# A change to a kernel

A Trainium2 kernel in raw Bass. Each change is traced through the code before it is run; then its result is given, and at the end why.

## The inputs

From the reference program:

~~~python
D_MODEL = 1024
BATCH = 1
SEQ = 512
DEPTH = 1
N_META = 16
BLOCK_Q = 128
EPS = 1e-6
NEG_INF = -1e30
SSM_WIDTH = D_MODEL // 2
SSM_GROUP = 16
SSM_GROUPS = SSM_WIDTH // SSM_GROUP
SSM_STATE = 64
DT_MIN = 1e-3
DT_MAX = 1e-1
ATT_HEADS = 4
QK_DIM = 64
V_DIM = 2 * QK_DIM
ATT_WIDTH = ATT_HEADS * V_DIM
QK_COLS = ATT_HEADS * 2 * QK_DIM
IN_COLS = SSM_WIDTH + 2 * QK_COLS + ATT_WIDTH + 2 * D_MODEL
SPLITS = (SSM_WIDTH,
          SSM_WIDTH + QK_COLS,
          SSM_WIDTH + 2 * QK_COLS,
          SSM_WIDTH + 2 * QK_COLS + ATT_WIDTH,
          SSM_WIDTH + 2 * QK_COLS + ATT_WIDTH + D_MODEL)
D_FF = ((8 * D_MODEL // 3 + 127) // 128) * 128
CONV_W = 3
DEPTH_2 = 2
GLA_HEADS = 4
GLA_DK = D_MODEL // 2 // GLA_HEADS
GLA_DV = D_MODEL // GLA_HEADS
GLA_GATE_RANK = 16
GLA_TAU = 16.0
GLA_CHUNK = 64
NSA_HEADS = 16
NSA_GROUPS = 4
NSA_HPG = NSA_HEADS // NSA_GROUPS
NSA_HEAD_DIM = D_MODEL // NSA_HEADS
CMP_BLOCK = 32
CMP_STRIDE = 16
CMP_HIDDEN = 256
SLC_BLOCK = 64
def setup_inputs(seed=0):
    out = dict(first_inputs(seed))
    for name, value in second_inputs(seed + 1).items():
        if name != "x":
            out[name + "_2"] = value
    return out
def setup_inputs(seed=0):
    import zlib
    import numpy as np
    out = dict(_drawn_inputs(seed))
    spreads = {}
    factors = {'ssm_a_re': 200.0,
     'ssm_glu_b': 8.0,
     'conv_b': 3.193,
     'gla_norm_g_2': 3.464,
     'nsa_cmp_pe_2': 3.792,
     'ssm_a_im': 10.739,
     'ssm_log_dt': 2.73,
     'ssm_b_re': 11.721,
     'ssm_b_im': 19.061,
     'ssm_c_re': 11.363,
     'ssm_c_im': 14.065}
    for name, (base, spread) in spreads.items():
        noise = np.random.default_rng([zlib.crc32(name.encode()), seed]).standard_normal(out[name].shape)
        drawn = base * np.exp(spread * noise) if base else spread * noise
        out[name] = __import__('jax').numpy.asarray(drawn.astype(out[name].dtype))
    for name, factor in factors.items():
        out[name] = (out[name] * factor).astype(out[name].dtype)
    return out
~~~

## The kernel

This version passes the check below. Parts that the changes do not touch are left out, as marked.

~~~python
from contextlib import ExitStack, contextmanager
import math
import numpy as np
import concourse.bass as bass
from concourse import mybir
F32 = mybir.dt.float32
I32 = mybir.dt.int32
U32 = mybir.dt.uint32
ALU = mybir.AluOpType
ACT = mybir.ActivationFunctionType
AX = mybir.AxisListType
P = 128
D = 1024
KD = D // P
SEQ = 512
META = 16
T1 = SEQ + META
HALF = T1 // 2
TT = SEQ // P
EPS = 1e-6
LN_EPS = 1e-5
# ... lines 22 to 29 left out
GH = 4
NH = 16
NG = 4
NCMP = 31
# ... lines 34 to 39 stand in the diff
    eye = np.eye(P, dtype=np.float32)
    c["ident"] = eye
    half = np.zeros((P, P), np.float32)
    half[:64, :64] = half[64:, 64:] = 1 / 64
    c["mean64"] = half
# ... lines 45 to 71 left out
    s["cos"], s["sin"] = rope(np.arange(SEQ))
    s["coscmp"], s["sincmp"] = rope(end)
    swap = np.zeros((P, P), np.float32)
    for b in (0, 64):
        for k in range(8):
# ... lines 77 to 86 stand in the diff
        for n in names:
            w = d[n].shape[1]
            out[n] = (at, at + w)
            at += w
# ... lines 91 to 98 left out
        ins.then_inc(self.sem, 1)
        self.eng.wait_ge(self.sem, self.n)
class Weights:
    def __init__(self, ring, landed, used):
# ... lines 103 to 108 stand in the diff
        self.total[n % RING] += 16 * len(parts)
        self.target.append(self.total[n % RING])
        return n
    def slot(self, n):
        return self.ring[:, n % RING, :]
    def retire(self, n, ins):
        ins.then_inc(self.used, 1)
        self.n_used += 1
        self.free[n] = (self.used, self.n_used)
    def retired_by(self, n, sem, value):
        self.free[n] = (sem, value)
# ... lines 120 to 129 stand in the diff
def slab_view(k, w):
    return lambda s: s[:, 0:k * w].rearrange("p (k w) -> p k w", k=k)
def tile_of(v, r=P):
    return v[0:r]
TILES1 = [(P, t, META + P * t) for t in range(TT)] + [(META, TT, 0)]
TILES2 = [(P, t, P * t) for t in range(TT)]
HALVES = ((0, HALF), (HALF, T1))
class Program:
    def __init__(self, nc, A, places1, places2, root):
        self.nc, self.A, self.p1, self.p2, self.root, self.stage_sems = nc, A, places1, places2, root, []
        self.ps = root.enter_context(nc.psum_tensor("ps", [P, 8, 512], F32))
# ... lines 141 to 150 stand in the diff
            yield ctx
    def recycle_semaphores(self):
# ... lines 153 to 158 stand in the diff
        return s
    def sems(self, tag, *names):
        return [self.sem(f"{tag}_{x}") for x in names]
    def sb(self, ctx, name, shape, dt=F32):
        return ctx.enter_context(self.nc.sbuf_tensor(name, shape, dt))
    def const(self, which, name):
        a, b = (self.p1 if which == 1 else self.p2)[name]
        return self.A[f"const{which}"][:, a:b]
    def fm_slabs(self, w, c0, n, width=256):
        k = w.shape[0] // P
        return [self.W.add((slab_view(k, width), w[:, c0 + i * width:c0 + (i + 1) * width]
                            .rearrange("(k p) w -> p k w", p=P))) for i in range(n)]
    def tm_slabs(self, w, c0=0):
        return [self.W.add((slab_view(2, D), w[i * 256:(i + 1) * 256, c0:c0 + D]
                            .rearrange("(k p) w -> p k w", p=P))) for i in range(w.shape[0] // 256)]
    def cmp_slabs(self, w):
        return [self.W.add(*[(lambda s, h=h: s[64 * h:64 * h + 64, :].rearrange("p (k w) -> p k w", k=8),
# ... lines 176 to 191 stand in the diff
        self.n_glu = self.fm_slabs(A["ssm_glu_w"][0], 0, 1, 512)
        self.n_so, self.n_ao = [], []
        for i in range(2):
            self.n_so += self.fm_slabs(A["w_ssm_out"][0], i * 512, 1, 512)
            self.n_ao += self.fm_slabs(A["w_att_out"][0], i * 512, 1, 512)
# ... lines 197 to 208 left out
        self.n_moe = [self.moe_slabs(0)]
# ... lines 210 to 217 left out
    def fm_product(self, slab, kt, w, col, rhs, spans, done, m=P):
        v = slab_view(kt, w)(self.W.slot(slab))
        for bank, a, b in spans:
            for k in range(kt):
                ins = self.nc.tensor.matmul(self.ps[0:m, bank, 0:b - a], v[:, k, col:col + m], rhs(k, a, b),
                                            start=(k == 0), stop=(k == kt - 1))
        ins.then_inc(done, 1)
        return ins
    def tm_product(self, pe, slabs, lhsT, done, before=0, bank_free=None):
        n = 2 * len(slabs)
        for i, s in enumerate(slabs):
            self.W.arrived(pe, s)
            v = slab_view(2, D)(self.W.slot(s))
            for kk in range(2):
                k = 2 * i + kk
                for t in range(TT):
# ... lines 234 to 239 left out
                    if k == n - 1:
                        ins.then_inc(done, 1)
# ... lines 242 to 245 left out
    def norm_stage(self, tag, tiles, src, dst, dstT, kind, gam, bet, eps, loads=(), to_dram=None):
        nc, ps, W = self.nc, self.ps, self.W
        with self.new_stage() as ctx:
# ... lines 249 to 253 left out
            loaded, epsset, centred, rs, normed, turned, evac, dve_own, act_own = self.sems(
# ... lines 255 to 257 left out
            def _(act):
# ... lines 259 to 274 left out
                for i, (r, t, c0) in enumerate(tiles):
                    for hf in range(2):
                        act.wait_ge(turned, 2 * i + hf + 1)
                        v = ps[:, (2 * i + hf) % 8, :].rearrange("p (k c) -> p k c", k=4)[:, :, 0:r]
                        nc.scalar.copy(dstT[:, 4 * hf:4 * hf + 4, c0:c0 + r], v).then_inc(evac, 1)
# ... lines 280 to 324 left out
            def _(sp):
                W.send(sp)
                if to_dram is not None:
                    for i, (r, t, c0) in enumerate(tiles):
                        sp.wait_ge(normed, i + 1)
                        sp.dma_start(to_dram[t * P:(t + 1) * P, :], dst[:, t, :]).then_inc(self.out_stored, 16)
                    sp.wait_ge(self.out_stored, 16 * n)
    def s5_prepare(self, m, first_loads):
        nc, ps, W, A = self.nc, self.ps, self.W, self.A
        with self.new_stage() as ctx:
            ident = self.ident
# ... lines 336 to 343 left out
            loaded, par, padded, turned, sin_in, sin_out, own = self.sems(
# ... lines 345 to 362 left out
            def _(act):
                for to, frm in loads:
                    act.dma_start(to, frm).then_inc(loaded, 16)
                act.wait_ge(sin_in, 1)
                nc.scalar.activation(v["sn"], v["r"], ACT.Sin).then_inc(sin_out, 1)
                nc.scalar.activation(v["sh"], v["r"], ACT.Sin, scale=0.5).then_inc(sin_out, 1)
                for i in range(4):
                    act.wait_ge(turned, i + 1)
                    nc.scalar.copy(m["s5m"][:, i, :, :], ps[:, i, :].rearrange("p (t c) -> p t c", t=4))
            @block.vector
            def _(dve):
# ... lines 374 to 379 left out
                def reduce_by(x, parts):
                    src = x
                    for c in parts:
                        link(V.scalar_tensor_tensor(v["r"], v["kf"], -c, src, ALU.mult, ALU.add))
                        src = v["r"]
# ... lines 385 to 444 left out
            def _(pe):
                pe.wait_ge(loaded, 16 * (len(loads) + len(first_loads)))
                pe.wait_ge(padded, 1)
                for i in range(4):
                    for t in range(4):
                        src = bpad[:, i, 4 * t:4 * t + 4].rearrange("p j g c -> p (j g c)") if i < 2 else \
                            cpad[:, i - 2, t].rearrange("p g c -> p (g c)")
                        ins = nc.tensor.transpose(ps[:, i, t * P:(t + 1) * P], src, ident[:])
                    ins.then_inc(turned, 1)
            @block.sync
            def _(sp):
                for to, frm in first_loads:
                    sp.dma_start(to, frm).then_inc(loaded, 16)
                sp.wait_ge(loaded, 16 * (len(loads) + len(first_loads)))
                W.send(sp)
    def project_and_s5(self, m):
        nc, ps, W = self.nc, self.ps, self.W
# ... lines 462 to 565 left out
            def _(sp):
                W.send(sp)
    def qk_norm_stage(self, m):
        nc, ps, W, A = self.nc, self.ps, self.W, self.A
# ... lines 570 to 656 left out
            def _(sp):
                W.send(sp)
    def diff_attention(self, m):
        nc, ps, W = self.nc, self.ps, self.W
        units = [(hd, i) for hd in range(H1) for i in range(TT + 1)]
# ... lines 662 to 772 left out
            def _(sp):
                W.send(sp)
    def mix_stage(self, m):
        nc, ps, W, A = self.nc, self.ps, self.W, self.A
# ... lines 777 to 906 left out
            def _(sp):
                W.send(sp)
    def ffn_stage(self, hT, gT):
        nc, ps, W, A, h = self.nc, self.ps, self.W, self.A, self.h
# ... lines 911 to 985 left out
            def _(sp):
                W.send(sp)
    def first_block(self, stop=None):
        A, sb = self.A, self.sb
        with ExitStack() as ctx:
            m = {"hT": sb(ctx, "hT", [P, KD, T1]), "s5m": sb(ctx, "s5m", [P, 4, 4, P]),
                 "pw": sb(ctx, "pw", [P, 3, PAIRS, SC]), "dcol": sb(ctx, "dcol", [P, 4])}
            with ExitStack() as mid:
                m["qkvT"] = sb(mid, "qkvT", [P, 16, T1])
                m["gateT"] = sb(mid, "gateT", [P, 16, T1])
# ... lines 996 to 1021 left out
    def gla_project(self, m):
        nc, ps, W, A = self.nc, self.ps, self.W, self.A
        with self.new_stage() as ctx:
            sb = self.sb
            xT, qd, kn, kt = m["xT"], m["qd"], m["kn"], m["kt"]
# ... lines 1027 to 1031 left out
            X, mn, e = (sb(ctx, n, [P, GH, SEQ]) for n in ("gl_x", "gl_mn", "gl_e"))
# ... lines 1033 to 1093 left out
            def _(dve):
# ... lines 1095 to 1103 left out
                for hd in range(GH):
# ... lines 1105 to 1110 left out
                    V.tensor_tensor(mn[:, hd].rearrange("p (n t) -> p n t", t=64), c3,
                                    c3[:, :, 63:64].broadcast_to([P, 8, 64]), ALU.subtract).then_inc(dd_done, 1)
                dve.wait_ge(qk_out, 8)
                for hd in range(GH):
                    dve.wait_ge(eb_done, 2 * hd + 2)
                    V.tensor_copy(m["dec"][:, hd, :], e[:, hd].rearrange("p (n t) -> p n t", t=64)[:, :, 63]).then_inc(own, 1)
                    V.scalar_tensor_tensor(qd[:, hd], qd[:, hd], float(P) ** -0.5, e[:, hd], ALU.mult, ALU.mult).then_inc(own, 1)
# ... lines 1118 to 1123 left out
            def _(sp):
                W.send(sp)
    def gla_chunks(self, m):
        nc, ps, W = self.nc, self.ps, self.W
        with self.new_stage() as ctx:
# ... lines 1129 to 1134 left out
            loaded, zeroed, kt_done, kt_out, s_done, s_out, kv_done, st_done, o_done, o_out = self.sems(
                "gc", "loaded", "zeroed", "kt_done", "kt_out", "s_done", "s_out", "kv_done", "st_done", "o_done", "o_out")
            units = [(n, hd) for n in range(8) for hd in range(GH)]
            N = len(units)
            block = ctx.enter_context(nc.Block())
            def rows(n):
                return slice(64 * (n % 2), 64 * (n % 2) + 64)
            @block.tensor
            def _(pe):
# ... lines 1144 to 1148 left out
                for it in range(N + 2):
                    if it < N:
                        n, hd = units[it]
                        c = slice(64 * n, 64 * n + 64)
                        if it >= 2:
                            pe.wait_ge(s_out, it - 1)
# ... lines 1155 to 1162 left out
                    if u >= 0:
                        n, hd = units[u]
                        pe.wait_ge(s_out, u + 1)
# ... lines 1166 to 1176 left out
            def _(act):
                act.dma_start(mask[:], self.const(2, "glamask")).then_inc(loaded, 16)
                for t in range(TT):
                    act.wait_ge(kt_done, t + 1)
                    nc.scalar.copy(ktok[:, t, :], ps[:, t, :]).then_inc(kt_out, 1)
                for t in range(TT):
                    for hd in range(GH):
                        act.wait_ge(o_done, GH * (2 * t + 1) + hd + 1)
                        nc.scalar.copy(o[:, t, 256 * hd:256 * hd + 256], ps[:, 2 + hd, 0:256])\
                            .then_inc(o_out, 1)
            @block.vector
            def _(dve):
                V = nc.vector
                V.memset(S[:], 0.0).then_inc(zeroed, 1)
                dve.wait_ge(zeroed, 1)
                dve.wait_ge(loaded, 16)
                for it in range(N):
# ... lines 1194 to 1197 left out
                    V.copy_predicated(S[rows(n), it % 4, :], mask[rows(n), :].bitcast(U32), ps[rows(n), it % 2, 0:64])\
                        .then_inc(s_out, 1)
# ... lines 1200 to 1210 left out
            def _(sp):
                W.send(sp)
    def gla_out(self, m):
        nc, ps, W, A, h = self.nc, self.ps, self.W, self.A, self.h
        with self.new_stage() as ctx:
# ... lines 1216 to 1221 left out
            loaded, start, rs, o_ready, turned, t_out, y_done, y_out, own, actown = self.sems(
# ... lines 1223 to 1225 left out
            def _(pe):
                for t in range(TT):
                    pe.wait_ge(o_ready, t + 1)
                    for k in range(KD):
                        ins = nc.tensor.transpose(ps[:, 2 * t + k // 4, (k % 4) * P:(k % 4) * P + P], o[:, t, k * P:(k + 1) * P],
                                                  self.ident[:])
                    ins.then_inc(turned, 1)
                pe.wait_ge(t_out, TT)
                self.tm_product(pe, self.n_go, lambda k, t: oT[:, k, P * t:P * (t + 1)], y_done)
            @block.scalar
            def _(act):
                act.dma_start(gn[:], A["gla_norm_g_2"][0].partition_broadcast(P)).then_inc(loaded, 16)
# ... lines 1238 to 1245 left out
                for t in range(TT):
                    act.wait_ge(turned, t + 1)
                    nc.scalar.copy(oT[:, :, P * t:P * (t + 1)],
                                   ps[:, 2 * t:2 * t + 2, :].rearrange("p b (k c) -> p (b k) c", k=4)).then_inc(t_out, 1)
            @block.vector
            def _(dve):
                link = Chain(dve, own)
                V = nc.vector
                V.memset(eps[:], LN_EPS).then_inc(start, 1)
# ... lines 1255 to 1261 left out
                for t in range(TT):
                    dve.wait_ge(y_done, t + 1)
                    x = h[:, t, :].rearrange("p (a c) -> p a c", a=2)
                    V.scalar_tensor_tensor(x, x, ALPHA, ps[:, 2 * t:2 * t + 2, :], ALU.mult, ALU.add).then_inc(y_out, 1)
# ... lines 1266 to 1272 stand in the diff
            wr = sb(ctx, tag + "_wr", [P, KD, NE])
# ... lines 1274 to 1291 stand in the diff
                pe.wait_ge(loaded, 16 * len(loads))
                for t in range(TT):
                    for k in range(KD):
# ... lines 1295 to 1343 stand in the diff
                V = nc.vector
                def rank(dst, x, n, below):
                    link(V.memset(beats[:, :, 0:n, :], 0.0))
                    for c in range(4):
                        for a, b, op in ((0, c, ALU.is_gt), (c + 1, 4, ALU.is_ge)):
                            if a < b:
                                link(V.tensor_tensor(beats[:, c, 0:n, a:b], x[:, :, c:c + 1].broadcast_to([P, n, b - a]),
                                                     x[:, :, a:b], op))
                    for c in range(1, 4):
# ... lines 1353 to 1359 stand in the diff
                rank(by4(sel), by4(biased), 16, 2.0)
# ... lines 1361 to 1404 stand in the diff
                m = {"xT": xT, "qd": sb(gl, "qd", [P, GH, SEQ]), "kn": sb(gl, "kn", [P, GH, SEQ]),
                     "kt": sb(gl, "kt", [P, GH, SEQ]), "v": sb(gl, "gv", [P, TT, D]), "r": sb(gl, "gr", [P, TT, D]),
                     "dec": sb(gl, "dec", [P, GH, 8])}
                self.gla_project(m)
                m["o"] = sb(gl, "go", [P, TT, D])
                self.gla_chunks(m)
# ... lines 1411 to 1421 stand in the diff
            self.norm_stage("l1", TILES2, h, h, xT, "ln", g, b, LN_EPS, loads=ln_loads(0, 1))
            self.nsa(xT)
            if stop == "nsa":
# ... lines 1425 to 1431 stand in the diff
        with ExitStack() as ctx:
            m = {"xT": xT, "qT": sb(ctx, "nqT", [P, KD, SEQ]), "kd": sb(ctx, "nkd", [P, 2, NG, SEQ]),
                 "vsw": sb(ctx, "nvsw", [P, TT, 512]), "gates": sb(ctx, "ngates", [P, TT, 48]),
# ... lines 1435 to 1441 left out
    def nsa_project(self, m):
        nc, ps, W, A = self.nc, self.ps, self.W, self.A
        with self.new_stage() as ctx:
            sb = self.sb
            xT, kd = m["xT"], m["kd"]
            raw = sb(ctx, "np_raw", [P, 2, SEQ])
            t2 = sb(ctx, "np_t2", [P, 2, SEQ])
# ... lines 1449 to 1452 left out
            loaded, pr_done, raw_out, sw_done, rope_done, kc_out, v_done, v_out, g_done, g_out, dup, own, cosd = self.sems(
# ... lines 1454 to 1466 left out
            def _(pe):
# ... lines 1468 to 1510 left out
                ins.then_inc(g_done, 1)
                W.retired_by(self.n_gate, g_done, 1)
            @block.scalar
            def _(act):
                for to, frm in loads:
                    act.dma_start(to, frm).then_inc(loaded, 16)
                for it, (kind, n, i, what) in enumerate(tiles):
                    if kind == "rope":
# ... lines 1519 to 1523 left out
                        nc.scalar.copy(raw[:, r % 2], ps[:, it % 4, :]).then_inc(raw_out, 1)
                for t in range(TT):
                    act.wait_ge(v_done, t + 1)
                    nc.scalar.copy(m["vsw"][:, t, :], ps[:, (6 + t) % 8, :]).then_inc(v_out, 1)
                act.wait_ge(g_done, 1)
# ... lines 1529 to 1531 left out
            def _(dve):
# ... lines 1533 to 1536 left out
                for it, (kind, n, i, what) in enumerate(tiles):
                    if kind == "flat":
                        dve.wait_ge(pr_done, it + 1)
                        src = ps[:, it % 4, :].rearrange("p (n t) -> p n t", t=16)
# ... lines 1541 to 1554 left out
                    V.scalar_tensor_tensor(t2[:, 0], raw[:, s], scale, cos[:], ALU.mult, ALU.mult).then_inc(cosd, 1)
# ... lines 1556 to 1558 left out
                    if what[0] == "q":
                        V.tensor_tensor(m["qT"][:, what[1], :], t2[:, 0], t2[:, 1], ALU.add).then_inc(rope_done, 1)
# ... lines 1561 to 1573 left out
            def _(sp):
                W.send(sp)
                for j in range(2):
                    for i in range(2):
                        sp.wait_ge(rope_done, 8 + 2 * j + i + 1)
                        for g in range(2):
                            a, b = slice(64 * g, 64 * g + 64), slice(64 - 64 * g, 128 - 64 * g)
                            sp.dma_start(kd[b, j, 2 * i + g, :], kd[a, j, 2 * i + g, :]).then_inc(dup, 16)
                sp.wait_ge(dup, 16 * 8)
    def nsa_compress(self, m):
        nc, ps, W, A = self.nc, self.ps, self.W, self.A
        with self.new_stage() as ctx:
# ... lines 1586 to 1591 left out
            t1 = sb(ctx, "cm_t1", [P, 2 * C2])
            cs = sb(ctx, "cm_cs", [P, 2 * NCMP])
            swap = sb(ctx, "cm_swap", [P, P])
            loaded, h_done, h_out, k_done, k_out, sw_done, v_done, v_out, own = self.sems(
# ... lines 1596 to 1604 left out
            def _(pe):
                for kv in range(2):
                    for q in range(4):
# ... lines 1608 to 1610 left out
                        for p8 in range(8):
                            pos = 8 * q + p8
                            half, p16 = divmod(pos, 16)
# ... lines 1614 to 1640 left out
            def _(act):
                for to, frm in loads:
                    act.dma_start(to, frm).then_inc(loaded, 16)
                for kv in range(2):
                    act.wait_ge(h_done, kv + 1)
                    nc.scalar.activation(h1[:, kv].rearrange("p k a c -> p (k a) c"), ps[:, 4 * kv:4 * kv + 4, 0:C2], ACT.Silu)\
                        .then_inc(h_out, 1)
                act.wait_ge(k_done, 1)
                nc.scalar.copy(raw[:], ps[:, 0, 0:2 * C2]).then_inc(k_out, 1)
                act.wait_ge(v_done, 1)
                nc.scalar.copy(m["vc"][:].rearrange("p g d -> p (g d)"), ps[0:NCMP, 1, 0:256]).then_inc(v_out, 1)
            @block.vector
            def _(dve):
# ... lines 1654 to 1657 left out
                def by4(x):
                    return x.rearrange("p (g n) -> p g n", g=4)
# ... lines 1660 to 1667 left out
            def _(sp):
                W.send(sp)
    def nsa_attention(self, m):
        nc, ps, W = self.nc, self.ps, self.W
        with self.new_stage() as ctx:
# ... lines 1673 to 1681 left out
            loaded, s_done, c_read, maxed, exped, w_done, t_done, t_out, o_done, o_out, own = self.sems(
# ... lines 1683 to 1685 left out
            units = [(hd, i) for hd in range(NH) for i in range(TT)]
# ... lines 1687 to 1790 left out
            def _(sp):
                W.send(sp)
    def nsa_out(self, m):
        nc, ps, W, h = self.nc, self.ps, self.W, self.h
# ... lines 1795 to 1798 left out
            def _(pe):
                self.tm_product(pe, self.n_no, lambda k, t: m["xT"][:, k, P * t:P * (t + 1)], y_done)
            @block.vector
            def _(dve):
                for t in range(TT):
                    dve.wait_ge(y_done, t + 1)
                    x = h[:, t, :].rearrange("p (a c) -> p a c", a=2)
                    nc.vector.scalar_tensor_tensor(x, x, ALPHA, ps[:, 2 * t:2 * t + 2, :], ALU.mult, ALU.add).then_inc(y_out, 1)
            @block.sync
            def _(sp):
                W.send(sp)
def build(nc, A, out, places1, places2, stop=None):
# ... lines 1811 to 1819 left out
                def _(sp):
                    for n in range(K.W.sent - RING, K.W.sent):
                        K.W.arrived(sp, n)
# ... lines 1823 to 1830 left out
    arrays, A = {}, {}
# ... lines 1832 to 1836 left out
        A[name] = nc.dram_tensor(f"in_{name}", a.shape, _mybir.dt.from_np(a.dtype), kind="ExternalInput").ap()
# ... lines 1838 to 1841 left out
~~~

## The check

Each version is built for the chip and then run in the instruction-level simulator with its race detector on. The run must end, and the outputs must be finite and agree with the reference within bounds. A version can fail by a data race, a semaphore race, a deadlock, NaN or inf, wrong values, a read of memory that it has not written, or a refusal by the build. The simulator fills memory that was never written with NaN and refuses most reads of bytes that still belong to an earlier tile.

## Change 1, to the kernel above

~~~diff
--- before.py
+++ after.py
@@ -34,6 +34,9 @@
 NE = 16
 ALPHA = 4 ** 0.25
 EG = 4
+NGRP = NE // EG
+NB = SEQ // P + NGRP - 1
+XROW = D + EG
 RING = 6
 def constants():
     c = {}
@@ -77,10 +80,8 @@
             swap[b + k + 8, b + k] = 1
             swap[b + k, b + 8 + k] = 1
     s["swap"] = swap
-    pick = np.zeros((P, NE, P), np.float32)
-    for e in range(NE):
-        pick[e, e] = 1
-    s["pick"] = pick.reshape(P, -1)
+    s["before"] = (np.arange(P)[:, None] < np.arange(P)[None]).astype(np.float32)
+    s["block"] = np.broadcast_to(np.arange(NB, dtype=np.float32), (P, NB))
     c2 = np.concatenate(list(s.values()), 1)
     def places(d, names):
         at, out = 0, {}
@@ -103,6 +104,7 @@
         self.ring, self.landed, self.used = ring, landed, used
         self.parts, self.target, self.total = [], [], [0] * RING
         self.sent, self.n_used, self.free = 0, 0, {}
+        self.held = None
     def add(self, *parts):
         n = len(self.parts)
         self.parts.append(parts)
@@ -120,10 +122,12 @@
     def send(self, sp):
         while self.sent < len(self.parts) and (self.sent < RING or self.sent - RING in self.free):
             n = self.sent
-            if n >= RING:
+            if n == self.held:
+                break
+            if n >= RING and self.free[n - RING]:
                 sp.wait_ge(*self.free[n - RING])
             for view, src in self.parts[n]:
-                sp.dma_start(view(self.slot(n)), src).then_inc(self.landed[n % RING], 16)
+                sp.dma_start(view(self.slot(n)), src() if callable(src) else src).then_inc(self.landed[n % RING], 16)
             self.sent += 1
     def arrived(self, pe, n):
         pe.wait_ge(self.landed[n % RING], self.target[n])
@@ -141,10 +145,14 @@
         self.ring = self.sb(root, "ring", [P, RING, 2048])
         self.ident = self.sb(root, "ident", [P, P])
         self.h = self.sb(root, "h", [P, TT + 1, D])
+        self.x_slots = nc.dram_tensor("x_slots", (NB * P, XROW), F32).ap()
+        self.y_slots = nc.dram_tensor("y_slots", (NB * P, D), F32).ap()
         self.W = Weights(self.ring, self.sems("slab_landed", *range(RING)), self.sem("slab_used"))
         self.out_stored = self.sem("out_stored")
         self.stage_sems = []
+        self.group = [None] * NB
         self.weight_order()
+        self.W.held = self.n_moe[0][0][0]
     @contextmanager
     def new_stage(self):
         with ExitStack() as ctx:
@@ -153,6 +161,7 @@
         self.nc.clear_and_free_semaphores(self.stage_sems)
         self.stage_sems = []
         self.nc.all_engine_barrier()
+        self.W.free = {n: None for n in self.W.free}
     def sem(self, name):
         s = self.nc.alloc_semaphore(name=name)
         self.stage_sems.append(s)
@@ -176,16 +185,25 @@
                               w[i * 512:(i + 1) * 512, :].rearrange("(k p) w -> p k w", p=64)) for h in range(2)])
                 for i in range(4)]
     def moe_slabs(self, l):
-        groups = []
-        for g in range(NE // EG):
-            gu, dn = [], []
-            for e in range(g * EG, g * EG + EG):
-                gu.append((self.fm_slabs(self.A["moe_w_gate_2"][l, e], 0, 1)[0],
-                           self.fm_slabs(self.A["moe_w_up_2"][l, e], 0, 1)[0]))
-            for e in range(g * EG, g * EG + EG):
-                dn += self.tm_slabs(self.A["moe_w_down_2"][l, e])
-            groups.append((gu, dn))
-        return groups
+        units = [[None] * 3 for _ in range(NB * EG)]
+        for it in range(len(units) + 2):
+            for u, down in ((it, False), (it - 2, True)):
+                if not 0 <= u < len(units):
+                    continue
+                blk, e = divmod(u, EG)
+                def expert(name, blk=blk, e=e):
+                    return self.A[name][l][bass.ds(self.group[blk] * EG + e, 1)]
+                if down:
+                    units[u][2] = self.W.add((slab_view(2, D), lambda expert=expert: expert("moe_w_down_2")
+                                              .rearrange("o (k p) w -> p (o k) w", p=P)))
+                    continue
+                for half in range(2):
+                    units[u][half] = self.W.add(*[
+                        (lambda s, j=j: s.rearrange("p (k w) -> p k w", k=4)[:, :, 256 * j:256 * j + 256],
+                         lambda name=name, half=half, expert=expert: expert(name)[:, 512 * half:512 * half + 512, :]
+                         .rearrange("o (k p) w -> p (o k) w", p=P))
+                        for j, name in enumerate(("moe_w_gate_2", "moe_w_up_2"))])
+        return units
     def weight_order(self):
         A = self.A
         self.n_in = self.fm_slabs(A["w_in"][0], 0, 16)
@@ -1266,7 +1284,7 @@
             @block.sync
             def _(sp):
                 W.send(sp)
-    def moe_stage(self, tag, groups, xT, pick):
+    def moe_stage(self, tag, units, next_held, xT, first):
         nc, ps, W, A, h = self.nc, self.ps, self.W, self.A, self.h
         with self.new_stage() as ctx:
             sb = self.sb
@@ -1274,18 +1292,33 @@
             br = sb(ctx, tag + "_br", [P, NE])
             s, biased, sel, w, gate = (sb(ctx, f"{tag}_{n}", [P, TT * NE]) for n in ("s", "biased", "sel", "w", "gate"))
             beats = sb(ctx, tag + "_beats", [P, 4, 16, 4])
-            gs = sb(ctx, tag + "_gs", [P, 16])
-            gsel = sb(ctx, tag + "_gsel", [P, 16])
+            gs, gsel, place = (sb(ctx, f"{tag}_{n}", [P, 16]) for n in ("gs", "gsel", "place"))
             ws = sb(ctx, tag + "_ws", [P, 2, TT])
-            gateT = sb(ctx, tag + "_gateT", [NE, SEQ])
-            sg, t1 = (sb(ctx, f"{tag}_{n}", [P, 2, SEQ]) for n in ("sg", "t1"))
-            hT = sb(ctx, tag + "_hT", [P, 2 * EG, SEQ])
-            loaded, lg_done, s_out, gate_done, gt_done, gt_out, gu_done, b_done, sg_out, h_done, y_done, y_out, own = self.sems(
-                tag, "loaded", "lg_done", "s_out", "gate_done", "gt_done", "gt_out", "gu_done", "b_done", "sg_out",
-                "h_done", "y_done", "y_out", "own")
+            before, ones = sb(ctx, tag + "_before", [P, P]), sb(ctx, tag + "_ones", [P, P])
+            count, nblk, first_blk = (sb(ctx, f"{tag}_{n}", [P, NGRP]) for n in ("count", "nblk", "first_blk"))
+            blockno, gidf = sb(ctx, tag + "_blockno", [P, NB]), sb(ctx, tag + "_gidf", [P, NB])
+            gid = sb(ctx, tag + "_gid", [P, NB], I32)
+            slotf = sb(ctx, tag + "_slotf", [P, TT])
+            slot = sb(ctx, tag + "_slot", [P, TT], U32)
+            rows = sb(ctx, tag + "_rows", [P, TT, XROW])
+            xb = sb(ctx, tag + "_xb", [P, 2, XROW])
+            gw = sb(ctx, tag + "_gw", [P, 2, EG])
+            xbT = sb(ctx, tag + "_xbT", [P, 2, KD, P])
+            sg = sb(ctx, tag + "_sg", [P, 2, 256])
+            hb = sb(ctx, tag + "_hb", [P, 2, 256])
+            hT = sb(ctx, tag + "_hT", [P, 2, 2, P])
+            yb = sb(ctx, tag + "_yb", [P, 2, D])
+            yg = sb(ctx, tag + "_yg", [P, TT, D])
+            (loaded, zeroed, ones_set, rows_in, lg_done, s_out, g_done, cum_done, gid_done, slot_done, sent, xt_done, xt_out,
+             gu_done, sg_out, h_done, t_done, t_out, d_done, y_out, y_in, h_out, own) = self.sems(
+                tag, "loaded", "zeroed", "ones_set", "rows_in", "lg_done", "s_out", "g_done", "cum_done", "gid_done", "slot_done",
+                "sent", "xt_done", "xt_out", "gu_done", "sg_out", "h_done", "t_done", "t_out", "d_done",
+                "y_out", "y_in", "h_out", "own")
+            x_in, y_stored = self.sems(tag + "_x_in", 0, 1), self.sems(tag + "_y_stored", 0, 1)
             loads = [(wr[:], A["moe_w_router_2"].rearrange("(k p) e -> p k e", p=P)),
-                     (br[:], A["moe_b_router_2"].partition_broadcast(P))]
-            NGR = len(groups)
+                     (br[:], A["moe_b_router_2"].partition_broadcast(P)),
+                     (before[:], self.const(2, "before")), (blockno[:], self.const(2, "block"))]
+            NU = len(units)
             block = ctx.enter_context(nc.Block())
             @block.tensor
             def _(pe):
@@ -1295,49 +1328,135 @@
                         ins = nc.tensor.matmul(ps[:, 0, NE * t:NE * (t + 1)], xT[:, k, P * t:P * (t + 1)], wr[:, k, :],
                                                start=(k == 0), stop=(k == KD - 1))
                 ins.then_inc(lg_done, 1)
-                pe.wait_ge(gate_done, 1)
-                for t in range(TT):
-                    ins = nc.tensor.transpose(ps[0:NE, 7, P * t:P * (t + 1)], gate[:, NE * t:NE * (t + 1)], self.ident[:])
-                ins.then_inc(gt_done, 1)
-                for g, (gu, dn) in enumerate(groups):
-                    for e, slabs in enumerate(gu):
-                        ee = g * EG + e
-                        for i in range(2):
-                            y = 2 * ee + i
-                            if e == 0 and g:
-                                pe.wait_ge(y_out, TT * (g - 1) + i + 1)
-                            if y >= 2:
-                                pe.wait_ge(h_done, y - 1)
-                            else:
-                                pe.wait_ge(s_out, 1)
-                            b = 2 * (y % 2)
-                            for j, n in enumerate(slabs):
-                                W.arrived(pe, n)
-                                self.fm_product(n, KD, 256, i * P, lambda k, a, c: xT[:, k, a:c], [(b + j, 0, SEQ)], gu_done)
-                                if i == 1:
-                                    W.retired_by(n, gu_done, 2 * y + j + 1)
-                            if i == 0:
-                                if e == 0 and g:
-                                    pe.wait_ge(y_out, TT * (g - 1) + 3)
-                                if ee == 0:
-                                    pe.wait_ge(gt_out, 1)
-                                nc.tensor.matmul(ps[:, 4 + ee % 2, :], pick[:, ee, :], gateT[:], start=True, stop=True)\
-                                    .then_inc(b_done, 1)
-                    pe.wait_ge(h_done, 2 * EG * (g + 1))
-                    if g:
-                        pe.wait_ge(y_out, TT * g)
-                    self.tm_product(pe, dn, lambda k, t: hT[:, k, P * t:P * (t + 1)], y_done, before=TT * g)
+                pe.wait_ge(g_done, 1)
+                pe.wait_ge(ones_set, 1)
+                for t in range(TT):
+                    nc.tensor.matmul(ps[:, 1, 4 * t:4 * t + 4], before[:], gsel[:, 4 * t:4 * t + 4], start=True, stop=(t == 0))
+                    for t2 in range(t):
+                        nc.tensor.matmul(ps[:, 1, 4 * t:4 * t + 4], ones[:], gsel[:, 4 * t2:4 * t2 + 4], start=False,
+                                         stop=(t2 == t - 1))
+                for t in range(TT):
+                    ins = nc.tensor.matmul(ps[:, 1, 16:20], ones[:], gsel[:, 4 * t:4 * t + 4], start=(t == 0), stop=(t == TT - 1))
+                ins.then_inc(cum_done, 1)
+                def turn_x(blk, q):
+                    if q == 0:
+                        pe.wait_ge(x_in[blk % 2], 16 * (blk // 2 + 1))
+                    if 2 * blk + q:
+                        pe.wait_ge(xt_out, 2 * blk + q)
+                    for k in range(4):
+                        ins = nc.tensor.transpose(ps[:, 7, P * k:P * (k + 1)], xb[:, blk % 2, P * (4 * q + k):P * (4 * q + k + 1)],
+                                                  self.ident[:])
+                    ins.then_inc(xt_done, 1)
+                turn_x(0, 0)
+                turn_x(0, 1)
+                for it in range(NU + 2):
+                    if it < NU:
+                        blk, e = divmod(it, EG)
+                        if e == 0:
+                            pe.wait_ge(xt_out, 2 * blk + 2)
+                        if it >= 2:
+                            pe.wait_ge(h_done, it - 1)
+                        elif it == 1:
+                            pe.wait_ge(slot_done, 1)
+                        for half in range(2):
+                            n = units[it][half]
+                            W.arrived(pe, n)
+                            v = slab_view(4, 512)(W.slot(n))
+                            for k in range(4):
+                                ins = nc.tensor.matmul(ps[:, it % 2, :], xbT[:, blk % 2, 4 * half + k, :], v[:, k, :],
+                                                       start=(half == 0 and k == 0), stop=(half == 1 and k == 3))
+                            if half == 0:
+                                W.retire(n, ins)
+                        ins.then_inc(gu_done, 1)
+                        W.retired_by(n, gu_done, it + 1)
+                        if e in (1, 2) and blk + 1 < NB:
+                            turn_x(blk + 1, e - 1)
+                    u = it - 1
+                    if 0 <= u < NU:
+                        pe.wait_ge(h_done, u + 1)
+                        if u:
+                            pe.wait_ge(t_out, u)
+                        for k in range(2):
+                            ins = nc.tensor.transpose(ps[:, 2, P * k:P * (k + 1)], hb[:, u % 2, P * k:P * (k + 1)], self.ident[:])
+                        ins.then_inc(t_done, 1)
+                    u = it - 2
+                    if u >= 0:
+                        blk, e = divmod(u, EG)
+                        n = units[u][2]
+                        W.arrived(pe, n)
+                        pe.wait_ge(t_out, u + 1)
+                        if e == 0 and blk >= 2:
+                            pe.wait_ge(y_out, blk - 1)
+                        v = slab_view(2, D)(W.slot(n))
+                        for k in range(2):
+                            for hf in range(2):
+                                ins = nc.tensor.matmul(ps[:, 3 + 2 * (blk % 2) + hf, :], hT[:, u % 2, k, :],
+                                                       v[:, k, 512 * hf:512 * hf + 512], start=(e == 0 and k == 0),
+                                                       stop=(e == EG - 1 and k == 1))
+                        ins.then_inc(d_done, 1)
+                        W.retired_by(n, d_done, u + 1)
             @block.scalar
             def _(act):
                 for to, frm in loads:
                     act.dma_start(to, frm).then_inc(loaded, 16)
+                for t in range(TT):
+                    nc.scalar.copy(rows[:, t, 0:D], h[:, t, :]).then_inc(rows_in, 1)
                 act.wait_ge(lg_done, 1)
                 nc.scalar.activation(s[:], ps[:, 0, 0:TT * NE], ACT.Sigmoid).then_inc(s_out, 1)
-                for y in range(2 * NE):
-                    act.wait_ge(gu_done, 2 * y + 1)
-                    if y >= 2:
-                        act.wait_ge(h_done, y - 1)
-                    nc.scalar.activation(sg[:, y % 2], ps[:, 2 * (y % 2), :], ACT.Silu).then_inc(sg_out, 1)
+                def load_x(blk):
+                    if blk >= 2:
+                        act.wait_ge(xt_done, 2 * (blk - 1))
+                        act.wait_ge(h_done, EG * (blk - 1))
+                    act.dma_start(xb[:, blk % 2, :], self.x_slots[P * blk:P * (blk + 1), :]).then_inc(x_in[blk % 2], 16)
+                def copy_x(blk, q):
+                    act.wait_ge(xt_done, 2 * blk + q + 1)
+                    nc.scalar.copy(xbT[:, blk % 2, 4 * q:4 * q + 4, :].rearrange("p k c -> p (k c)"), ps[:, 7, :])\
+                        .then_inc(xt_out, 1)
+                act.wait_ge(sent, 16 * (TT + (NB if first else 0)))
+                load_x(0)
+                load_x(1)
+                copy_x(0, 0)
+                copy_x(0, 1)
+                for it in range(NU + 1):
+                    if it < NU:
+                        blk, e = divmod(it, EG)
+                        act.wait_ge(gu_done, it + 1)
+                        if it >= 2:
+                            act.wait_ge(h_done, it - 1)
+                        nc.scalar.activation(sg[:, it % 2], ps[:, it % 2, 0:256], ACT.Silu).then_inc(sg_out, 1)
+                        if e in (1, 2) and blk + 1 < NB:
+                            copy_x(blk + 1, e - 1)
+                    u = it - 1
+                    if u >= 0:
+                        act.wait_ge(t_done, u + 1)
+                        if u >= 2:
+                            act.wait_ge(d_done, u - 1)
+                        nc.scalar.copy(hT[:, u % 2].rearrange("p k c -> p (k c)"), ps[:, 2, 0:256]).then_inc(t_out, 1)
+                        if u % EG == EG - 1 and u // EG + 2 < NB:
+                            load_x(u // EG + 2)
+            @block.gpsimd
+            def _(pool):
+                if first:
+                    nc.gpsimd.memset(yg[:, 0:2, :], 0.0).then_inc(zeroed, 1)
+                    pool.wait_ge(zeroed, 1)
+                    z = yg[:, 0:2, :].rearrange("p a c -> p (a c)")[:, 0:XROW]
+                    for blk in range(NB):
+                        pool.dma_start(self.x_slots[P * blk:P * (blk + 1), :], z).then_inc(sent, 16)
+                base = 16 * NB if first else 0
+                if first:
+                    pool.wait_ge(sent, base)
+                pool.wait_ge(slot_done, 1)
+                for t in range(TT):
+                    nc.gpsimd.indirect_dma_start(self.x_slots, bass.IndirectOffsetOnAxis(slot[:, t:t + 1], 0),
+                                                 rows[:, t, :], None).then_inc(sent, 16)
+                for blk in range(NB):
+                    pool.wait_ge(y_out, blk + 1)
+                    pool.dma_start(self.y_slots[P * blk:P * (blk + 1), :], yb[:, blk % 2, :]).then_inc(y_stored[blk % 2], 16)
+                for i in range(2):
+                    pool.wait_ge(y_stored[i], 16 * ((NB + 1 - i) // 2))
+                for t in range(TT):
+                    nc.gpsimd.indirect_dma_start(yg[:, t, :], None, self.y_slots,
+                                                 bass.IndirectOffsetOnAxis(slot[:, t:t + 1], 0)).then_inc(y_in, 16)
             @block.vector
             def _(dve):
                 link = Chain(dve, own)
@@ -1353,7 +1472,8 @@
                         link(V.tensor_tensor(beats[:, 0, 0:n, :], beats[:, 0, 0:n, :], beats[:, c, 0:n, :], ALU.add))
                     link(V.tensor_scalar(dst, beats[:, 0, 0:n, :], below, None, ALU.is_lt))
                 def by4(x, n=16):
-                    return x[:].rearrange("p (a b) -> p a b", a=n)
+                    return x[:, :].rearrange("p (a b) -> p a b", a=n)
+                V.memset(ones[:], 1.0).then_inc(ones_set, 1)
                 dve.wait_ge(loaded, 16 * len(loads))
                 dve.wait_ge(s_out, 1)
                 link(V.tensor_tensor(by4(biased, TT), by4(s, TT), br[:].unsqueeze(1).broadcast_to([P, TT, NE]), ALU.add))
@@ -1361,44 +1481,71 @@
                 link(V.tensor_tensor(w[:], sel[:], biased[:], ALU.mult))
                 link(V.reduce_sum(gs[:], by4(w), AX.X))
                 rank(by4(gsel, 4), by4(gs, 4), 4, 1.0)
+                link(V.tensor_copy(place[:], gsel[:]))
+                link(V.tensor_copy(gs[:], gsel[:]))
+                V.tensor_copy(count[:, 0:1], gsel[:, 0:1]).then_inc(g_done, 1)
+                dve.wait_ge(g_done, 1)
                 link(V.tensor_tensor(w[:], sel[:], s[:], ALU.mult))
-                link(V.tensor_tensor(by4(w), by4(w), gsel[:].unsqueeze(2).broadcast_to([P, 16, 4]), ALU.mult))
+                link(V.tensor_tensor(by4(w), by4(w), gs[:].unsqueeze(2).broadcast_to([P, 16, 4]), ALU.mult))
                 link(V.reduce_sum(ws[:, 0], by4(w, TT), AX.X))
                 link(V.reciprocal(ws[:, 1], ws[:, 0]))
-                V.tensor_tensor(by4(gate, TT), by4(w, TT), ws[:, 1].unsqueeze(2).broadcast_to([P, TT, NE]), ALU.mult)\
-                    .then_inc(gate_done, 1)
-                dve.wait_ge(gt_done, 1)
-                V.tensor_copy(gateT[:], ps[0:NE, 7, :]).then_inc(gt_out, 1)
-                for y in range(2 * NE):
-                    g, u = divmod(y, 2 * EG)
-                    dve.wait_ge(sg_out, y + 1)
-                    dve.wait_ge(gu_done, 2 * y + 2)
-                    dve.wait_ge(b_done, y // 2 + 1)
-                    if y:
-                        dve.wait_ge(h_done, y)
-                    link(V.tensor_tensor(t1[:, y % 2], sg[:, y % 2], ps[:, 2 * (y % 2) + 1, :], ALU.mult))
-                    V.tensor_tensor(hT[:, u, :], t1[:, y % 2], ps[:, 4 + (y // 2) % 2, :], ALU.mult).then_inc(h_done, 1)
-                    if u == 2 * EG - 1:
-                        for t in range(TT):
-                            dve.wait_ge(y_done, TT * g + t + 1)
-                            if g:
-                                dve.wait_ge(y_out, TT * (g - 1) + t + 1)
-                            x = h[:, t, :].rearrange("p (a c) -> p a c", a=2)
-                            V.scalar_tensor_tensor(x, x, ALPHA if g == 0 else 1.0, ps[:, 2 * t:2 * t + 2, :],
-                                                   ALU.mult, ALU.add).then_inc(y_out, 1)
+                link(V.tensor_tensor(by4(gate, TT), by4(w, TT), ws[:, 1].unsqueeze(2).broadcast_to([P, TT, NE]), ALU.mult))
+                link(V.reduce_sum(rows[:, :, D:XROW], gate[:].rearrange("p (t g e) -> p t e g", t=TT, g=NGRP), AX.X))
+                dve.wait_ge(cum_done, 1)
+                link(V.tensor_copy(count[:], ps[:, 1, 16:20]))
+                link(V.tensor_scalar(nblk[:], count[:], 0.0, None, ALU.is_gt))
+                for k in range(1, SEQ // P):
+                    link(V.scalar_tensor_tensor(nblk[:], count[:], float(P * k), nblk[:], ALU.is_gt, ALU.add))
+                link(V.memset(first_blk[:], 0.0))
+                for g in range(1, NGRP):
+                    link(V.tensor_tensor(first_blk[:, g:g + 1], first_blk[:, g - 1:g], nblk[:, g - 1:g], ALU.add))
+                link(V.tensor_scalar(gidf[:], blockno[:], first_blk[:, 1:2], None, ALU.is_ge))
+                for g in range(2, NGRP):
+                    link(V.scalar_tensor_tensor(gidf[:], blockno[:], first_blk[:, g:g + 1], gidf[:], ALU.is_ge, ALU.add))
+                V.tensor_copy(gid[:], gidf[:]).then_inc(gid_done, 1)
+                link(V.tensor_scalar(first_blk[:], first_blk[:], float(P), None, ALU.mult))
+                link(V.tensor_tensor(by4(gs, TT), by4(ps[:, 1, 0:16], TT), first_blk[:].unsqueeze(1).broadcast_to([P, TT, NGRP]),
+                                     ALU.add))
+                link(V.tensor_tensor(gs[:], gs[:], place[:], ALU.mult))
+                link(V.reduce_sum(slotf[:], by4(gs, TT), AX.X))
+                dve.wait_ge(rows_in, TT)
+                V.tensor_copy(slot[:], slotf[:]).then_inc(slot_done, 1)
+                for it in range(NU):
+                    blk, e = divmod(it, EG)
+                    dve.wait_ge(sg_out, it + 1)
+                    if e == 0:
+                        dve.wait_ge(x_in[blk % 2], 16 * (blk // 2 + 1))
+                        link(V.tensor_copy(gw[:, blk % 2, :], xb[:, blk % 2, D:XROW]))
+                    if it >= 2:
+                        dve.wait_ge(t_done, it - 1)
+                    V.scalar_tensor_tensor(hb[:, it % 2], sg[:, it % 2], gw[:, blk % 2, e:e + 1], ps[:, it % 2, 256:512],
+                                           ALU.mult, ALU.mult).then_inc(h_done, 1)
+                    done = [it - 3] if it < NU - 1 else [it]
+                    for u in done:
+                        if u >= 0 and u % EG == EG - 1:
+                            blk = u // EG
+                            dve.wait_ge(d_done, u + 1)
+                            if blk >= 2:
+                                dve.wait_ge(y_stored[blk % 2], 16 * (blk // 2))
+                            V.tensor_copy(yb[:, blk % 2, :].rearrange("p (a c) -> p a c", a=2),
+                                          ps[:, 3 + 2 * (blk % 2):5 + 2 * (blk % 2), :]).then_inc(y_out, 1)
+                for t in range(TT):
+                    dve.wait_ge(y_in, 16 * TT)
+                    V.scalar_tensor_tensor(h[:, t, :], h[:, t, :], ALPHA, yg[:, t, :], ALU.mult, ALU.add).then_inc(h_out, 1)
             @block.sync
             def _(sp):
+                sp.wait_ge(gid_done, 1)
+                self.group = [sp.value_load(gid[0:1, b:b + 1], min_val=0, max_val=NGRP - 1) for b in range(NB)]
+                W.held = next_held
                 W.send(sp)
     def second_block(self, out, stop=None):
         A, sb = self.A, self.sb
         with ExitStack() as ctx:
             xT = sb(ctx, "xT", [P, KD, SEQ])
-            pick = sb(ctx, "pick", [NE, NE, P])
             g, b = sb(ctx, "ln_g", [P, D]), sb(ctx, "ln_b", [P, D])
             h = self.h
             def ln_loads(i, j):
                 return [(g[:], A["ln_g_2"][i, j].partition_broadcast(P)), (b[:], A["ln_b_2"][i, j].partition_broadcast(P))]
-            pa, pb = self.p2["pick"]
             self.recycle_semaphores()
             self.norm_stage("x0", TILES2, h, None, xT, None, None, None, 0.0)
             with ExitStack() as gl:
@@ -1411,11 +1558,10 @@
                 self.gla_out(m)
             if stop == "gla":
                 return
-            pick_load = [(pick[:], A["const2"][0:NE, pa:pb].rearrange("p (e c) -> p e c", e=NE))]
-            self.norm_stage("l0", TILES2, h, h, xT, "ln", g, b, LN_EPS, loads=ln_loads(0, 0) + pick_load)
+            self.norm_stage("l0", TILES2, h, h, xT, "ln", g, b, LN_EPS, loads=ln_loads(0, 0))
             if stop == "ln0":
                 return
-            self.moe_stage("m0", self.n_moe[0], xT, pick)
+            self.moe_stage("m0", self.n_moe[0], self.n_moe[1][0][0], xT, True)
             if stop == "moe0":
                 return
             self.recycle_semaphores()
@@ -1425,7 +1571,7 @@
                 return
             self.recycle_semaphores()
             self.norm_stage("l2", TILES2, h, h, xT, "ln", g, b, LN_EPS, loads=ln_loads(1, 0))
-            self.moe_stage("m1", self.n_moe[1], xT, pick)
+            self.moe_stage("m1", self.n_moe[1], None, xT, False)
             self.norm_stage("l3", TILES2, h, h, None, "ln", g, b, LN_EPS, loads=ln_loads(1, 1), to_dram=out[0])
     def nsa(self, xT):
         A, sb, h = self.A, self.sb, self.h
~~~

### Trace

1. Hunks in order.
   - Constants: `NGRP`=4, `NB`=4+4-1=7, `XROW`=1028. Const2 loses `pick` and gains `before` [128,128] and `block` [128,7].
   - `Weights`: `held`, callable sources, a skipped wait where `free` is None; `recycle_semaphores` sets every `free` entry to None.
   - `Program`: DRAM `x_slots` [896,1028], `y_slots` [896,1024], `group`.
   - `moe_slabs`: 28 units of three slabs, addressed at run time.
   - `moe_stage`: routed blocks in place of dense experts; banks 0-1 gate/up, 2 turned h, 3-6 down, 7 turned x; new semaphores.
   - `second_block`: `pick` goes, arguments change.

2. Can seven blocks overflow? Four groups with counts summing to 512 need at most 4+3 blocks, so 7 suffices. `first_blk` is the running sum of `nblk`; `gidf` counts how many of `first_blk[1..3]` a block number reaches, hence 0..3. The expert index is at most 3*4+3=15, in range.

3. Are the positions right? `before[k,m]` is 1 for k<m, so `before.T @ gsel` counts earlier tokens of the tile, and `ones` adds earlier tiles. In bank 1 each tile's group runs to its stop before the next `start`; the PSUM page says a start clears the bank's bits but not its data, so finished columns survive. Counts go to 16:20. `gsel` keeps one group per token (beats below 1.0), so `gs*place` summed gives 128*first block + position. Values below 896 convert exactly.

4. DVE chain. `place` and `gs` copies are linked; the small `count` copy raises `g_done`, and DVE waits for it. PE reads `gsel`, which nothing rewrites. `gs` serves as the mask, then is overwritten after linked operations. `rows[:, :, D:XROW]` gets [128,4,4], the chosen group's four gates; ACT fills 0:D, disjoint bytes. `dve.wait_ge(rows_in, TT)` precedes `slot_done`, so Pool sees both halves.

5. Banks 0 and 1 at the start. ACT reads logits in bank 0; PE's unit 0 writes it after `g_done`, which follows `s_out`. DVE reads bank 1 until `slot_done`; unit 1 has `pe.wait_ge(slot_done, 1)`. No collision there.

6. Scatter. Pool zeroes `yg[:,0:2]` (2048 values, 1028 used), waits `zeroed`, fills seven blocks (sent=112), waits 112, then issues four scatters: 176 in all. ACT waits 16*(4+7)=176. In m1 it is 64. The four scatters are in flight together to one DRAM tensor, but the row indices are distinct by step 3, so bytes do not overlap. Whether the detector judges by true rows is not shown. In m1 unfilled rows hold m0 values: finite and never gathered.

7. x loads. `x_in[0]` reaches 16 for block 0 and 32 for block 2. `load_x(2)` waits `xt_done` 2 and `h_done` 4, so both transposes and the `gw` copy of block 0 are over. Block 6: `xt_done` 10, `h_done` 20, value 64. `turn_x(blk,q)` waits `xt_out` 2*blk+q before writing bank 7. `copy_x` of block b overwrites the `xbT` of b-2 during b-1, after a `gu_done` that follows its last reader on PE.

8. Pipeline, units 0, 1, a middle one, last.
   - it=0: PE fills bank 0, `gu_done`=1; ACT Silu; DVE copies `gw`, writes `hb[:,0]`, `h_done`=1.
   - it=1: bank 1, `turn_x(1,0)`, transpose of unit 0 after `h_done` 1.
   - it=2: waits `h_done` 1, bank 0 reused; `turn_x(1,1)`; transpose of unit 1 after `t_out` 1; down of unit 0 after `t_out` 1.
   - it=12 (block 3): ACT waits `gu_done` 13, then `t_done` 12 and `d_done` 10 for unit 11. PE did down of unit 9 at it=11, so 10 is there. `load_x(4)` needs `xt_done` 6 and `h_done` 12, already implied.
   - it=28, 29: transpose of unit 27, down of 26 and 27; `d_done`=28.

   Could ACT's `copy_x` block PE? It waits on `turn_x` of the same iteration, which needs only earlier copies and a load issued one iteration before. No cycle.

9. Down accumulation. Banks 3,4 for even blocks and 5,6 for odd ones; start only at e=0,k=0 in each, and nothing else touches those banks while the group is open. Block 2 begins at it=10 after `y_out` 1. DVE evacuates block 0 at its it=6 with `d_done` 4, which PE reached at its it=5. At it=26 u=23 gives block 5; at it=27 `done=[27]` gives block 6. All seven are evacuated.

10. Stores and gather. `yb` reuse waits `y_stored[blk%2]` at 16*(blk//2). Pool's final waits are 64 for parity 0 (blocks 0,2,4,6) and 48 for parity 1. Gathers raise `y_in` to 64 and DVE waits 64 before ALPHA*h+yg. `yg` is wholly overwritten. ACT's reading of `h` precedes through `rows_in`.

11. Operands. `scalar_tensor_tensor` takes `sg` in SBUF, a pointer scalar, and one PSUM tensor: within the PSUM page's limit of one PSUM tensor input. GpSimd touches SBUF and DRAM only. Matmul outputs are at most 512 fp32, within one bank.

12. Weight math. Slab view [4,512] holds gate in 0:256 and up in 256:512, rows 512*half+128k+p, matching `xbT[:, ., 4*half+k]`. Down rows k*128+p match `hT`. Gating h before a linear down product equals the dense sum.

13. Ring order. `add` order is unit it half 0, half 1, then down it-2; PE consumes the same. Half 0 is retired on `used`, the rest on `gu_done` and `d_done`. Two-part slabs raise the target by 32 and PE waits for the full target. `send` runs when PE's program is already traced, so all m0 slabs have `free` entries and go out inside m0, where `group` holds values.

14. Do held slabs wait on a cleared semaphore? Between the recycle before "x0" and m0 none is cleared. Before "l2" the recycle turns entries to None, and m1 skips the wait; nsa_out's DVE waited `y_done`, so PE had finished those slots, and the barrier orders the rest. `held` stops m1's slabs until new `gid` values are loaded. Callables bind their arguments by default, so no late binding.

15. Space: ring 48 KiB, h 20, xT 16, ln 8, and about 65 KiB in the stage, far below 208. `before` and `block` enter `s` before the concatenation; the name lists are left out.

16. Weighing. No ordering gap, miscounted wait or wrong index stands. The riskiest new access is the run-time weight fetch on SP, closed by `sp.wait_ge(gid_done, 1)` and the 0..3 bound; next is the unordered set of scatters of step 6. Residual doubt is the builder's register handling and the detector's view of indirect writes. The forecast is a pass.

Verdict before the run: it passes the check (chance of passing: 75 in 100).

### Result

The version passed the check.

## Why change 1 passed

A near version failed with a semaphore race:

~~~text
SemaphoreRace: PE (I-7038) waits for semaphore $176 m0_x_in >= 16, which can be met by Activation (I-7724) (incremented it to 16) and also by Activation (I-7725) (incremented it to 32): on hardware the wait may pass after either.
~~~

From that version to this one (the hunks that bear on the fault; 3 others are left out):

~~~diff
--- before.py
+++ after.py
@@ -1306,9 +1310,10 @@
             yb = sb(ctx, tag + "_yb", [P, 2, D])
             yg = sb(ctx, tag + "_yg", [P, TT, D])
-            (loaded, zeroed, ones_set, rows_in, lg_done, s_out, g_done, cum_done, gid_done, slot_done, sent, x_in, xt_done, xt_out,
-             gu_done, sg_out, h_done, t_done, t_out, d_done, y_out, y_stored, y_in, h_out, own) = self.sems(
+            (loaded, zeroed, ones_set, rows_in, lg_done, s_out, g_done, cum_done, gid_done, slot_done, sent, xt_done, xt_out,
+             gu_done, sg_out, h_done, t_done, t_out, d_done, y_out, y_in, h_out, own) = self.sems(
                 tag, "loaded", "zeroed", "ones_set", "rows_in", "lg_done", "s_out", "g_done", "cum_done", "gid_done", "slot_done",
-                "sent", "x_in", "xt_done", "xt_out", "gu_done", "sg_out", "h_done", "t_done", "t_out", "d_done",
-                "y_out", "y_stored", "y_in", "h_out", "own")
+                "sent", "xt_done", "xt_out", "gu_done", "sg_out", "h_done", "t_done", "t_out", "d_done",
+                "y_out", "y_in", "h_out", "own")
+            x_in, y_stored = self.sems(tag + "_x_in", 0, 1), self.sems(tag + "_y_stored", 0, 1)
             loads = [(wr[:], A["moe_w_router_2"].rearrange("(k p) e -> p k e", p=P)),
                      (br[:], A["moe_b_router_2"].partition_broadcast(P)),
@@ -1336,5 +1341,5 @@
                 def turn_x(blk, q):
                     if q == 0:
-                        pe.wait_ge(x_in, 16 * (blk + 1))
+                        pe.wait_ge(x_in[blk % 2], 16 * (blk // 2 + 1))
                     if 2 * blk + q:
                         pe.wait_ge(xt_out, 2 * blk + q)
@@ -1403,5 +1408,5 @@
                         act.wait_ge(xt_done, 2 * (blk - 1))
                         act.wait_ge(h_done, EG * (blk - 1))
-                    act.dma_start(xb[:, blk % 2, :], self.x_slots[P * blk:P * (blk + 1), :]).then_inc(x_in, 16)
+                    act.dma_start(xb[:, blk % 2, :], self.x_slots[P * blk:P * (blk + 1), :]).then_inc(x_in[blk % 2], 16)
                 def copy_x(blk, q):
                     act.wait_ge(xt_done, 2 * blk + q + 1)
@@ -1447,6 +1452,7 @@
                 for blk in range(NB):
                     pool.wait_ge(y_out, blk + 1)
-                    pool.dma_start(self.y_slots[P * blk:P * (blk + 1), :], yb[:, blk % 2, :]).then_inc(y_stored, 16)
-                pool.wait_ge(y_stored, 16 * NB)
+                    pool.dma_start(self.y_slots[P * blk:P * (blk + 1), :], yb[:, blk % 2, :]).then_inc(y_stored[blk % 2], 16)
+                for i in range(2):
+                    pool.wait_ge(y_stored[i], 16 * ((NB + 1 - i) // 2))
                 for t in range(TT):
                     nc.gpsimd.indirect_dma_start(yg[:, t, :], None, self.y_slots,
@@ -1509,5 +1515,5 @@
                     dve.wait_ge(sg_out, it + 1)
                     if e == 0:
-                        dve.wait_ge(x_in, 16 * (blk + 1))
+                        dve.wait_ge(x_in[blk % 2], 16 * (blk // 2 + 1))
                         link(V.tensor_copy(gw[:, blk % 2, :], xb[:, blk % 2, D:XROW]))
                     if it >= 2:
@@ -1515,11 +1521,11 @@
                     V.scalar_tensor_tensor(hb[:, it % 2], sg[:, it % 2], gw[:, blk % 2, e:e + 1], ps[:, it % 2, 256:512],
                                            ALU.mult, ALU.mult).then_inc(h_done, 1)
-                    u = it - 3
-                    for u in ([it - 3] if it < NU - 1 else [it - 3, it - 2, it - 1, it]):
+                    done = [it - 3] if it < NU - 1 else [it]
+                    for u in done:
                         if u >= 0 and u % EG == EG - 1:
                             blk = u // EG
                             dve.wait_ge(d_done, u + 1)
                             if blk >= 2:
-                                dve.wait_ge(y_stored, 16 * (blk - 1))
+                                dve.wait_ge(y_stored[blk % 2], 16 * (blk // 2))
                             V.tensor_copy(yb[:, blk % 2, :].rearrange("p (a c) -> p a c", a=2),
                                           ps[:, 3 + 2 * (blk % 2):5 + 2 * (blk % 2), :]).then_inc(y_out, 1)
~~~

The easiest break was the pair of x loads. ACT issues `load_x(0)` and `load_x(1)` back to back, so both are in flight. In the near version both raised one `x_in`, and PE's wait for 16 could be met by I-7724 or I-7725. Block 1 landing first could therefore release the transposes of block 0.

Here each load does `.then_inc(x_in[blk % 2], 16)`, and the readers wait for `16 * (blk // 2 + 1)`. Only block 0 can bring `x_in[0]` to 16. The next load on that semaphore, block 2, waits for `xt_done` 2 and `h_done` 4. PE and DVE have both passed their waits for 16 by then, so 32 cannot be mistaken for 16.

The rule comes from the message: a wait must not be satisfiable by an increment that it does not count and that is ordered neither after the wait nor after the increments it counts. The Trainium skill's DMA page supports it, asking for one semaphore per in-flight slot, because two DMAs sharing one can fill each other's count.

`y_stored[blk % 2]` gets the same treatment. The store of block b+2 needs a `y_out` that DVE raises only after waiting for the store of block b. The near message names only `x_in`; whether the shared `y_stored` would have been reported too is not run.

The trace in hindsight. The forecast was right. Step 7 has part of the ground: with the loads split by parity, the `xt_done` 2 and `h_done` 4 waits before block 2's load show that it comes after both readers' waits for 16 on `x_in[0]`. It used them for the reuse of `xb`, though, and never asked whether one wait could be met by two loads; step 10 likewise only counted `y_stored`. Step 16 ranked the weight fetch as riskiest instead.

The recounts agree: 176 and 64 for `sent`, 64 and 48 for `y_stored`, 28 for `d_done`.

The result settles two doubts for the simulator run: the four scatters in flight together to `x_slots`, and the builder's handling of the register-addressed weights. Step 15 left the name lists open, since they are left out; the pass settles that too. The chip is not run.

To carry over. When a change double-buffers DMA loads, check that two loads in flight never raise the same semaphore when a wait counts only one of them, and that the next load on each semaphore is issued only after the loads counted by the waits on the previous value have landed, or after those waits have passed.
